# A change to a kernel

A Trainium2 kernel in raw Bass. Each change is traced through the code before it is run; then its result is given, and at the end why.

## The inputs

From the reference program:

~~~python
D_MODEL = 1024
BATCH = 1
SEQ = 256
DEPTH = 2
HEAD_DIM = 64
N_HEADS = D_MODEL // HEAD_DIM
A_HEADS = 4
B_HEADS = 6
C_HEADS = N_HEADS - A_HEADS - B_HEADS
A_WIDTH = A_HEADS * HEAD_DIM
B_WIDTH = B_HEADS * HEAD_DIM
C_WIDTH = C_HEADS * HEAD_DIM
A_QK_DIM = HEAD_DIM // 2
ROPE_THETA = 500000.0
ROPE_FRACTION = 4
DILATED_BRANCHES = ((128, 1), (512, 4), (2048, 16))
DENSE_Q_BLOCK = 128
MOBA_BLOCK = 256
MOBA_TOP_K = 3
MOBA_Q_CHUNK = 16
MEM_LEN = 256
MEM_HEADS = 4
MEM_HEAD_DIM = 64
MEM_WIDTH = MEM_HEADS * MEM_HEAD_DIM
D_FF = 2816
NORM_EPS = 1e-6
NEG_INF = -1e30
POS_OFFSET_MAX = 4096
kernel_name = "hymba_style_diff_dilated_moba_macaron"
_drawn_inputs = setup_inputs
def setup_inputs(seed: int = 0) -> dict:
    key = jax.random.key(seed)
    ks = iter(jax.random.split(key, 40))
    L, D, F = DEPTH, D_MODEL, D_FF
    def nrm(shape, fan_in):
        return jax.random.normal(next(ks), shape, jnp.float32) * fan_in ** -0.5
    def gain(shape):
        return 1.0 + 0.01 * jax.random.normal(next(ks), shape, jnp.float32)
    x = jax.random.normal(next(ks), (BATCH, SEQ, D), jnp.float32)
    mem = jax.random.normal(next(ks), (BATCH, MEM_LEN, D), jnp.float32)
    positions = (jnp.arange(SEQ, dtype=jnp.int32)[None, :]
                 + jax.random.randint(next(ks), (BATCH, 1), 0, POS_OFFSET_MAX, dtype=jnp.int32))
    return {
        "x": x,
        "mem": mem,
        "positions": positions,
        "ffn1_norm": gain((L, D)),
        "ffn1_w_gate": nrm((L, D, F), D),
        "ffn1_w_up": nrm((L, D, F), D),
        "ffn1_w_down": nrm((L, F, D), F),
        "mix_norm": gain((L, D)),
        "w_in": nrm((L, D, 3 * D), D),
        "w_out": nrm((L, D, D), D),
        "diff_lambda_q1": 0.1 * jax.random.normal(next(ks), (L, A_QK_DIM), jnp.float32),
        "diff_lambda_k1": 0.1 * jax.random.normal(next(ks), (L, A_QK_DIM), jnp.float32),
        "diff_lambda_q2": 0.1 * jax.random.normal(next(ks), (L, A_QK_DIM), jnp.float32),
        "diff_lambda_k2": 0.1 * jax.random.normal(next(ks), (L, A_QK_DIM), jnp.float32),
        "diff_subln": gain((L, HEAD_DIM)),
        "memq_norm": gain((L, D)),
        "memkv_norm": gain((L, D)),
        "mem_w_q": nrm((L, D, MEM_WIDTH), D),
        "mem_w_kv": nrm((L, D, 2 * MEM_WIDTH), D),
        "mem_w_o": nrm((L, MEM_WIDTH, D), MEM_WIDTH),
        "ffn2_norm": gain((L, D)),
        "ffn2_w_gate": nrm((L, D, F), D),
        "ffn2_w_up": nrm((L, D, F), D),
        "ffn2_w_down": nrm((L, F, D), F),
        "final_norm": gain((D,)),
    }
def setup_inputs(seed=0):
    import zlib
    import numpy as np
    out = dict(_drawn_inputs(seed))
    spreads = {}
    factors = {'ffn1_norm': 8.0,
     'mix_norm': 5.772,
     'diff_subln': 34.508,
     'memq_norm': 8.0,
     'memkv_norm': 8.0,
     'ffn2_norm': 8.0,
     'final_norm': 32.618}
    for name, (base, spread) in spreads.items():
        noise = np.random.default_rng([zlib.crc32(name.encode()), seed]).standard_normal(out[name].shape)
        drawn = base * np.exp(spread * noise) if base else spread * noise
        out[name] = __import__('jax').numpy.asarray(drawn.astype(out[name].dtype))
    for name, factor in factors.items():
        out[name] = (out[name] * factor).astype(out[name].dtype)
    return out
~~~

## The kernel

This version passes the check below. Parts that the changes do not touch are left out, as marked.

~~~python
import math
from contextlib import ExitStack
import numpy as np
import concourse.bass as bass
from concourse import mybir
F32 = mybir.dt.float32
F32R = mybir.dt.float32r
BF16 = mybir.dt.bfloat16
I32 = mybir.dt.int32
ALU = mybir.AluOpType
ACT = mybir.ActivationFunctionType
AX = mybir.AxisListType
P = 128
D = 1024
SEQ = 256
MEM = 256
DEPTH = 2
FF = 2816
HD = 64
A_HEADS, B_HEADS, C_HEADS = 4, 6, 6
A_MAP = HD // 2
MEM_HEADS = 4
# ... lines 23 to 27 left out
TT = SEQ // P
KC = D // P
PIECE = 1024
RING = 6
RAW = 3
STEPS = FF // 256
HALF = 512
AQ, AK, AV = 0, 256, 512
BQ, BK, BV = 768, 1152, 1536
CQ, CK, CV = 1920, 2304, 2688
BLOCKS = 3 * D // HALF
PLACES = 6
P_FFN = 6 * STEPS
P_MID = 40
P_FFN2 = P_FFN + P_MID
P_LAYER = P_FFN2 + P_FFN
# ... lines 44 to 51 stand in the diff
N_PARAMS = 1 + TT + 4 + 1
N_GAINS = 5
K_CAUSAL, K_DILATED, K_ZERO, K_ID, K_ONE, K_FREQ = 0, 384, 768, 1024, 1152, 1280
K_COLS = K_FREQ + NF
def shape_constants():
    out = np.zeros((P, K_COLS), np.float32)
    for tile, first, keys in ((0, 0, 128), (1, 128, 256)):
        delta = (tile * P + np.arange(P))[:, None] - np.arange(keys)[None, :]
        count = np.zeros(delta.shape)
# ... lines 61 to 63 left out
        out[:, K_DILATED + first:K_DILATED + first + keys] = np.where(
            count > 0, math.sqrt(HD) * np.log(np.maximum(count, 1)), NEG)
    out[:, K_ID:K_ID + P] = np.eye(P)
    out[:, K_ONE:K_ONE + P] = 1.0
    theta = np.float32(ROPE_THETA)
    for at, rot in ((0, ROT), (ROT // 2, ROT_A)):
# ... lines 70 to 93 stand in the diff
        heads = heads_of(group)
        for i in range(len(heads) + 3):
            out = []
            if i < len(heads):
                out.append(("scores", heads[i]))
            if 0 <= i - 2 < len(heads):
# ... lines 100 to 107 stand in the diff
    def put(*parts):
        for x in parts:
            ev.extend(x if isinstance(x, list) else [x])
    def gain(*chunks):
        return [("mem_gain", kc) for kc in chunks]
    def qk(*pairs):
        return [("turn_qk", p) for p in pairs]
# ... lines 115 to 118 left out
    else:
        put(("in", (1, 1)), ("in", (1, 2)), ("in", (1, 3)), ("in", (2, 0)))
    put(("store_in", 1), ("rotate", "a"), gain(0, 1), ("in", (2, 1)), gain(2, 3), ("in", (2, 2)), qk(0, 1),
        gain(4, 5), ("in", (2, 3)), next(a), gain(6, 7), ("in", (3, 0)), ("store_in", 2), next(a))
    for j in range(1, 4):
        put(("in", (3, j)), next(a))
    put(("in", (4, 0)), ("store_in", 3), ("rotate", "b"), next(a), ("in", (4, 1)), next(a), ("in", (4, 2)), qk(2, 3),
        ("in", (4, 3)), next(b), ("in", (5, 0)), ("store_in", 4), qk(4), next(b))
# ... lines 127 to 146 stand in the diff
        heads, part = {}, []
# ... lines 148 to 163 stand in the diff
                count[what] += 1
            part.append((what, arg, n))
        assert piece == layer * P_LAYER + P_FFN2
        layers.append(part)
    return layers, count
def decoder_trunk(nc, t, constants, out):
    layers, count = number_events()
    with ExitStack() as ctx:
        def sb(name, shape, dt=F32):
            return ctx.enter_context(nc.sbuf_tensor(name, shape, dt))
        def sem(name):
            return ctx.enter_context(nc.semaphore(name))
# ... lines 176 to 179 left out
        c_hi = sb("c_hi", [P, KC, SEQ], F32R)
        c_lo = sb("c_lo", [P, KC, SEQ], F32R)
# ... lines 182 to 184 left out
        mem_k = sb("mem_k", [P, 2, MEM])
        mem_q = sb("mem_q", [P, 2, SEQ])
        mem_v = sb("mem_v", [P, TT, MEM_HEADS * HD])
        qkv = sb("qkv", [P, TT, 3 * D])
        qk_cols = sb("qk_cols", [P, 16, SEQ])
        mixed = sb("mixed", [P, TT, D])
        x_in = qkv[:, :, 0:D]
        mem_rows = qkv[:, :, 2 * D:3 * D]
        out_rows = qkv[:, :, 0:D]
        squares = mixed[:, :, :].rearrange("p t (k n) -> p (t k) n", n=SEQ)
# ... lines 195 to 202 stand in the diff
        rot_1 = sb("rot_1", [P, TT, 2 * B_HEADS * ROT])
        rot_2 = sb("rot_2", [P, TT, 2 * B_HEADS * ROT])
        gate = sb("gate", [P, HALF])
# ... lines 206 to 218 left out
        lam = sb("lam", [P, 4, DEPTH, 2])
# ... lines 220 to 224 left out
        sin_h = sb("sin_h", [P, TT, ROT])
        cos_a = sb("cos_a", [P, TT, ROT_A])
        sin_a = sb("sin_a", [P, TT, ROT_A])
# ... lines 228 to 234 stand in the diff
        gains_loaded = sem("gains_loaded")
        x_loaded = [sem(f"x_loaded{i}") for i in range(2)]
        mem_loaded = sem("mem_loaded")
# ... lines 238 to 240 left out
        pieces_used = sem("pieces_used")
# ... lines 242 to 266 left out
        mixed_turned = sem("mixed_turned")
        cols_rounded = sem("cols_rounded")
        cols_split = sem("cols_split")
# ... lines 270 to 275 left out
        rows0_stored = sem("rows0_stored")
        rows1_stored = sem("rows1_stored")
# ... lines 278 to 280 left out
        mem_k_stored = sem("mem_k_stored")
        mem_v_stored = sem("mem_v_stored")
        mem_q_stored = sem("mem_q_stored")
# ... lines 284 to 290 stand in the diff
        mixed_stored = sem("mixed_stored")
        final_loaded = sem("final_loaded")
        out_turned = sem("out_turned")
# ... lines 294 to 297 left out
        def raw(view):
            return view.bitcast(F32)
        def gain_col(layer, which, kc):
            at = (which * DEPTH + layer) * KC + kc
# ... lines 302 to 309 left out
        def last_piece(layer, what, arg):
            return next(n["piece"] for w, a, n in layers[layer] if w == what and a == arg) + 1
        def end_piece(stage):
            layer, which = stage // STAGES, stage % STAGES
            if which == 2:
                return last_piece(layer, "out", KC - 1)
            return layer * P_LAYER + (0, P_FFN, None, P_FFN2)[which]
        def ready_quarter(stage, p):
            if stage == 0:
                return x_turned, p + 1
# ... lines 320 to 325 stand in the diff
            return gain_rows[at:at + DEPTH * KC, :], t[name].rearrange("l (k p) -> (l k) p", p=P)
        owner = {n["map"] + j: n["head"] for part in layers for what, arg, n in part
                 if what == "scores" for j in range(len(arg.maps))}
        place_free = {m: owner[m - PLACES] + 1 for m in owner if m >= PLACES}
        n_heads = count["head"]
        block = ctx.enter_context(nc.Block())
        @block.sync
        def _(sp):
            def load_piece(n, i, source):
                slot = n % RAW
                if n >= RAW:
                    sp.wait_ge(pieces_split, n - RAW + 1 + RING * i)
                sp.dma_start(w_raw[:, slot, :].rearrange("p (k n) -> p k n", n=source.shape[-1]),
                             source).then_inc(weights_loaded[slot], 16)
# ... lines 340 to 391 left out
            sp.wait_ge(applied, n_heads)
# ... lines 393 to 400 left out
        def _(pool):
            count = [0]
            def link(ins):
                count[0] += 1
                ins.then_inc(pool_done, 1)
                pool.wait_ge(pool_done, count[0])
            def load(to, source, signal=params_loaded):
                pool.dma_start(to, source).then_inc(signal, 16)
# ... lines 409 to 418 left out
            def add_squares(stage):
                for p in range(4):
                    pool.wait_ge(x_squared, 4 * stage + p + 1)
                    pool.tensor_tensor(squares[:, 2 * p, :], squares[:, 2 * p, :], squares[:, 2 * p + 1, :],
                                       ALU.add).then_inc(squares_added, 1)
            for layer in range(DEPTH):
                add_squares(STAGES * layer)
                add_squares(STAGES * layer + 1)
                for what, arg, n in layers[layer]:
# ... lines 428 to 431 left out
                    first, heads, wide, rot, cos, sin, blocks = {
# ... lines 433 to 437 left out
                    pool.wait_ge(rows0_stored, layer * BLOCKS + blocks)
                    pool.wait_ge(rows1_stored, layer * BLOCKS + blocks)
# ... lines 440 to 455 left out
        def _(act):
            def prepare(n, i=0, start=False):
                if isinstance(n, int) and not RING <= n < PIECES and not (n < RING and start):
                    return
                slot = n % RING
                act.wait_ge(weights_loaded[n % RAW], 16 * (n // RAW + 1) + 16 * (RING // RAW) * i)
                if n >= RING:
                    act.wait_ge(pieces_used, n - RING + 1 + RING * i)
                act.activation(w_hi[:, slot, :], w_raw[:, n % RAW, :], ACT.Copy).then_inc(pieces_rounded, 1)
# ... lines 465 to 467 left out
            def columns(stage):
                for p in range(4):
                    act.wait_ge(x_updated, 4 * stage + p + 1)
                    if stage < LAST_STAGE:
                        for kc in (2 * p, 2 * p + 1):
                            act.activation(c_hi[:, kc, :], x_cols[:, kc, :], ACT.Copy,
                                           scale=stage_gain(stage, kc)).then_inc(cols_rounded, 1)
# ... lines 475 to 478 left out
            def ffn(f):
# ... lines 480 to 484 left out
                def round_hidden(s, i=0, used=None, to=h_hi):
                    act.wait_ge(hidden_ready, s + 1 + i)
                    if used is not None:
                        act.wait_ge(pieces_used, used + RING * i)
                    act.activation(to[:, :], hidden[:, :], ACT.Copy).then_inc(hidden_rounded, 1)
                ahead(base - 2, 4)
                act.wait_ge(rms_spread, f + 1)
                act.activation(rms_cols[:, :], bank[6][:, 0:SEQ], ACT.Copy).then_inc(rms_cols_ready, 1)
# ... lines 493 to 507 left out
            def middle(layer):
                done = layer * P_LAYER + P_FFN - 2
                for what, arg, n in layers[layer]:
# ... lines 511 to 513 left out
                    if what == "store_in":
                        b = arg
                        act.wait_ge(rms_ready, STAGES * layer + 2)
                        act.wait_ge(pieces_used, last_piece(layer, "in", (b, 3)))
                        act.activation(qkv[:, 0, b * HALF:(b + 1) * HALF], bank[(2 * b) % 4][:, :], ACT.Copy,
                                       scale=rms[:, 3, 0:1]).then_inc(rows0_stored, 1)
                    elif what == "store_k":
                        act.wait_ge(pieces_used, last_piece(layer, "mem_k", 1))
                        act.activation(mem_k[:, :, :], bank[MEM_K][:, :].rearrange("p (k n) -> p k n", k=2),
                                       ACT.Copy).then_inc(mem_k_stored, 1)
                    elif what == "store_q":
                        act.wait_ge(pieces_used, last_piece(layer, "mem_q", 1))
                        act.activation(mem_q[:, :, :], bank[MEM_Q][:, :].rearrange("p (k n) -> p k n", k=2),
                                       ACT.Copy).then_inc(mem_q_stored, 1)
                    elif what == "tables":
# ... lines 529 to 531 left out
                        act.activation(lam[:, 1, :, :], lam[:, 0, :, :], ACT.Exp).then_inc(lambdas_exp, 1)
# ... lines 533 to 538 left out
                    elif what == "turn_mem":
                        act.wait_ge(mem_turned, arg + 1)
                        act.activation(mem_cols[:, 2 * arg:2 * arg + 2, :],
                                       bank[4 + arg % 2][:, :].rearrange("p (k n) -> p k n", k=2),
                                       ACT.Copy).then_inc(mem_cols_ready, 1)
                    elif what == "mem_gain":
                        if arg == 0:
                            act.wait_ge(mem_cols_ready, 4)
                        act.activation(m_hi[:, arg, :], mem_cols[:, arg, :], ACT.Copy,
                                       scale=gain_col(layer, 3, arg)).then_inc(mem_rounded, 1)
                    elif what == "turn_qk":
                        act.wait_ge(qk_turned, n["turn_qk"] + 1)
                        act.activation(qk_cols[:, 2 * arg:2 * arg + 2, :],
# ... lines 552 to 562 stand in the diff
                        for j in range(len(arg.maps)):
                            m = n["map"] + j
                            wide = (128, 256) if arg.group != "m" else (256, 256)
                            act.wait_ge(masked, m + 1)
# ... lines 567 to 575 stand in the diff
                            last.then_inc(exped, 1)
            act.dma_start(const[:, K_ID:K_COLS], constants[:, K_ID:K_COLS]).then_inc(identity_loaded, 16)
            for which in range(2, 5):
                act.dma_start(*gain_load(which)).then_inc(gains_loaded, 16)
            act.wait_ge(gains_turned, 1)
            act.activation(gains[:, :], bank[7][:, 0:10 * KC], ACT.Copy).then_inc(gains_ready, 1)
# ... lines 582 to 596 left out
            for half in range(2):
                at = slice(half * HALF, (half + 1) * HALF)
# ... lines 599 to 601 left out
        def _(dve):
            count = [0]
            def link(ins):
                count[0] += 1
                ins.then_inc(vector_done, 1)
                dve.wait_ge(vector_done, count[0])
            def prepare(n, i=0, start=False):
                if isinstance(n, int) and not RING <= n < PIECES and not (n < RING and start):
                    return
                slot = n % RING
                dve.wait_ge(pieces_rounded, n + 1 + RING * i)
                dve.tensor_tensor(w_lo[:, slot, :], w_raw[:, n % RAW, :], raw(w_hi[:, slot, :]),
                                  ALU.subtract).then_inc(pieces_split, 1)
# ... lines 615 to 633 left out
            def spread(f):
                dve.tensor_scalar(diag[:, 0, :], ident, rms[:, 3, 0:1], None, ALU.mult)
                dve.tensor_scalar(diag[:, 1, :], ident, rms[:, 3, 1:2], None, ALU.mult).then_inc(diag_ready, 1)
            def residual(stage, first=None):
                for p in range(5):
                    if p < 4:
# ... lines 640 to 642 left out
                        if stage:
                            dve.tensor_tensor(x, b, x, ALU.add).then_inc(x_updated, 1)
                        else:
                            dve.tensor_copy(x, b).then_inc(x_updated, 1)
                    if p and first is not None:
# ... lines 648 to 651 left out
                        for k in (2 * q, 2 * q + 1):
                            dve.wait_ge(cols_rounded, first + k + 1)
                            dve.scalar_tensor_tensor(c_lo[:, k, :], x_cols[:, k, :], stage_gain(stage, k),
                                                     raw(c_hi[:, k, :]), ALU.mult,
                                                     ALU.subtract).then_inc(cols_split, 1)
                        if stage == 0 and q < RAW:
                            prepare(q, start=True)
            def ffn(f):
                base = ffn_piece(f)
                s0 = f * STEPS
                def scale_gate(s, used, i=0):
                    dve.wait_ge(pieces_used, used + RING * i)
                    dve.tensor_tensor(gate[:, :].rearrange("p (c n) -> p c n", c=2),
                                      bank[GATE][:, :].rearrange("p (c n) -> p c n", c=2),
                                      rms_cols[:, :].unsqueeze(1).broadcast_to([P, 2, SEQ]),
                                      ALU.mult).then_inc(gates_scaled, 1)
                def multiply(s, used, i=0):
                    dve.wait_ge(gates_active, s + 1 + i)
                    dve.scalar_tensor_tensor(gate[:, :].rearrange("p (c n) -> p c n", c=2),
                                             gate[:, :].rearrange("p (c n) -> p c n", c=2), 0.5,
                                             rms_cols[:, :].unsqueeze(1).broadcast_to([P, 2, SEQ]),
                                             ALU.mult, ALU.mult).then_inc(gates_weighted, 1)
                    dve.wait_ge(pieces_used, used + RING * i)
                    dve.wait_ge(gates_weighted, s + 1 + i)
                    dve.tensor_tensor(hidden[:, :], bank[UP][:, :], gate[:, :], ALU.mult).then_inc(hidden_ready, 1)
                def split_hidden(s, i=0, hi=h_hi, lo=h_lo):
                    dve.wait_ge(hidden_rounded, s + 1 + i)
                    dve.tensor_tensor(lo[:, :], hidden[:, :], raw(hi[:, :]),
                                      ALU.subtract).then_inc(hidden_split, 1)
# ... lines 681 to 698 left out
                scale_gate(s0 + STEPS - 1, n + 2)
                ahead(n, 3)
                multiply(s0 + STEPS - 1, n + 4)
# ... lines 702 to 708 stand in the diff
                link(dve.tensor_reduce(rms_a[:, 0, :], sq_a[:, :, :, :].rearrange("p t h d -> p (t h) d"),
                                       AX.X, ALU.add))
                rsqrt(rms_a[:, 3, :], rms_a[:, 0, :], rms_a[:, 0, :], rms_a[:, 2, :], HD, None)
                flat = out_a[:, :, :, :].rearrange("p t h d -> p (t h) d")
                factor = rms_a[:, 3, :].unsqueeze(2).broadcast_to([P, TT * A_HEADS, HD])
                link(dve.tensor_tensor(flat, flat, factor, ALU.mult))
                g = subln[:, layer, :].unsqueeze(1).broadcast_to([P, A_HEADS, HD])
                for tt in range(TT):
                    last = dve.tensor_tensor(mixed[:, tt, 0:A_HEADS * HD].rearrange("p (h d) -> p h d", d=HD),
                                             out_a[:, tt, :, :], g, ALU.mult)
                last.then_inc(mixed_stored, 1)
            def middle(layer):
                done = layer * P_LAYER + P_FFN - 2
                for what, arg, n in layers[layer]:
# ... lines 723 to 725 left out
                    if what == "store_in":
                        b = arg
                        dve.wait_ge(pieces_used, last_piece(layer, "in", (b, 3)))
                        dve.tensor_scalar(qkv[:, 1, b * HALF:(b + 1) * HALF], bank[(2 * b + 1) % 4][:, :],
                                          rms[:, 3, 1:2], None, ALU.mult).then_inc(rows1_stored, 1)
                    elif what == "store_v":
                        dve.wait_ge(pieces_used, last_piece(layer, "mem_v", 1))
                        dve.tensor_copy(mem_v[:, :, :], bank[MEM_V][:, :].rearrange("p (k n) -> p k n", k=2))\
                           .then_inc(mem_v_stored, 1)
# ... lines 735 to 745 left out
                    elif what == "mem_gain":
                        dve.wait_ge(mem_rounded, layer * KC + arg + 1)
                        dve.scalar_tensor_tensor(m_lo[:, arg, :], mem_cols[:, arg, :], gain_col(layer, 3, arg),
                                                 raw(m_hi[:, arg, :]), ALU.mult, ALU.subtract).then_inc(mem_split, 1)
                    elif what == "norm":
                        norm(STAGES * layer + arg)
                        if arg == 2:
                            link(dve.tensor_scalar(rms_scaled[:, :], rms[:, 3, :], -HD ** -0.5, None, ALU.mult))
# ... lines 754 to 765 stand in the diff
                            dve.wait_ge(scored, m + 1)
                            if m >= PLACES:
                                dve.wait_ge(probs_turned, place_free[m])
                            wide = (128, 256) if arg.group != "m" else (256, 256)
                            at = 0
                            for tt in range(TT):
                                if arg.group == "m":
                                    mask, scale = const[:, K_ZERO:K_ZERO + 256], rms_scaled[:, tt:tt + 1]
                                else:
                                    mask = const[:, arg.mask + at:arg.mask + at + wide[tt]]
# ... lines 776 to 781 left out
                    elif what == "turn":
                        h = n["head"]
                        dve.wait_ge(probs_turned, h + 1)
                        if h >= 2:
# ... lines 786 to 819 stand in the diff
                freq = const[:, K_FREQ:K_FREQ + NF]
                for tt in range(TT):
                    for part in range(2):
                        last = dve.tensor_scalar(angle[:, 0, part, tt, :], freq, pos_f[:, tt:tt + 1], None, ALU.mult)
# ... lines 824 to 879 left out
            for half in range(2):
                dve.wait_ge(out_turned, half + 1)
                at = slice(half * HALF, (half + 1) * HALF)
# ... lines 883 to 888 left out
            for half in range(2):
                at = slice(half * HALF, (half + 1) * HALF)
                dve.tensor_scalar(out_rows[:, 1, at], out_rows[:, 1, at], rms[:, 3, 1:2], None,
                                  ALU.mult).then_inc(out1_ready, 1)
        @block.tensor
        def _(pe):
            reader = {}
            def claim(b):
                if b in reader:
                    pe.wait_ge(*reader[b])
# ... lines 899 to 907 left out
            def signal(ins, c, closing):
                if c == KC - 1:
                    ins.then_inc(pieces_used, 1)
# ... lines 911 to 924 left out
            def ffn(f, cols_at):
                base = ffn_piece(f)
                s0 = f * STEPS
                def columns(n, b, i=0, wait_cols=False, halves=(0, 1)):
                    for half in halves:
                        slot = (n + half) % RING
                        pe.wait_ge(pieces_split, n + half + 1 + RING * i)
                        for k in range(4):
                            kc = 4 * half + k
                            if wait_cols:
                                pe.wait_ge(cols_split, cols_at + kc + 1)
                            for fc in range(2):
                                at = k * 256 + fc * P
# ... lines 938 to 940 left out
                        last.then_inc(pieces_used, 1)
                def down(n, s, first, final, i=0, hi=h_hi, lo=h_lo):
# ... lines 943 to 946 left out
                    for half in range(2):
                        slot = (n + half) % RING
                        pe.wait_ge(pieces_split, n + half + 1 + RING * i)
                        for c in range(KC):
                            at = c % 2 * SEQ
# ... lines 952 to 983 left out
            def half_product(n, half, b, lhs, rhs, ready):
# ... lines 985 to 991 left out
                last.then_inc(pieces_used, 1)
            def full_product(n, kc, first, final):
                pe.wait_ge(pieces_split, n + 1)
                for c in range(KC):
                    if first and c % 2 == 0:
                        claim(c // 2)
                    at = c % 2 * SEQ
# ... lines 999 to 1001 left out
            def middle(layer):
                c0 = layer * T_LAYER
                for what, arg, n in layers[layer]:
                    if what == "in":
# ... lines 1006 to 1008 left out
                        for k in range(2):
                            if b == 0:
                                pe.wait_ge(cols_split, c0 + T_MIX + 2 * j + k + 1)
# ... lines 1012 to 1017 left out
                        last.then_inc(pieces_used, 1)
# ... lines 1019 to 1023 left out
                    elif what == "turn_mem":
# ... lines 1025 to 1027 left out
                        for k in range(2):
                            for tt in range(TT):
                                at = k * 256 + tt * P
# ... lines 1031 to 1034 left out
                    elif what == "mem_k":
                        slot = n["piece"] % RING
                        if arg == 0:
                            claim(MEM_K)
                        half_product(n["piece"], arg, MEM_K, lambda k, kc, j: w(slot, k * 256 + j * P, k * 256 + (j + 1) * P),
                                     lambda k, kc, j: (m_hi[:, kc, :], m_lo[:, kc, :]),
                                     lambda kc: (mem_split, layer * KC + kc + 1))
                        reader[MEM_K] = (mem_k_stored, layer + 1)
# ... lines 1043 to 1054 stand in the diff
                            claim(MEM_Q)
                        half_product(n["piece"], arg, MEM_Q, lambda k, kc, j: w(slot, k * 256 + j * P, k * 256 + (j + 1) * P),
                                     lambda k, kc, j: col(kc, 0, SEQ),
# ... lines 1058 to 1081 stand in the diff
                        claim(b)
                        for k in range(2):
                            blk = 2 * arg + k
                            first = blk * P if blk < 4 else (BQ + (blk - 4) * P if blk < 10 else CQ + (blk - 10) * P)
                            for tt in range(TT):
                                at = k * 256 + tt * P
# ... lines 1088 to 1090 left out
                    elif what == "scores":
# ... lines 1092 to 1095 left out
                        elif not mem:
                            pe.wait_ge(qk_stored, layer * 8 + max(kb for _, kb, _, _ in arg.maps) // 2 + 1)
                        for j, (qb, kb, p0, ps) in enumerate(arg.maps):
# ... lines 1099 to 1101 left out
                            at = 0
                            for tt in range(TT):
                                keys = 256 if mem else (tt + 1) * P
                                q, k = (mem_q, mem_k) if mem else (qk_cols, qk_cols)
                                last = pe.matmul(bank[b][:, at:at + keys], q[p0:p0 + ps, qb, tt * P:(tt + 1) * P],
                                                 k[p0:p0 + ps, kb, 0:keys], start=True, stop=True)
                                at += keys
                            last.then_inc(scored, 1)
# ... lines 1110 to 1149 stand in the diff
                    pe.wait_ge(gains_loaded, 16 * N_GAINS)
                    pe.transpose(bank[7][:, 0:10 * KC], gain_rows[:, :], const[0:10 * KC, K_ID:K_ID + 10 * KC])\
                      .then_inc(gains_turned, 1)
                    reader[7] = (gains_ready, 1)
                pe.wait_ge(x_loaded[p // 2], 16)
                for k in range(2):
                    for tt in range(TT):
                        at = k * 256 + tt * P
# ... lines 1158 to 1184 left out
def kernel(**inputs):
# ... lines 1186 to 1189 left out
    def add(name, a):
# ... lines 1191 to 1199 left out
~~~

## The check

Each version is built for the chip and then run in the instruction-level simulator with its race detector on. The run must end, and the outputs must be finite and agree with the reference within bounds. A version can fail by a data race, a semaphore race, a deadlock, NaN or inf, wrong values, a read of memory that it has not written, or a refusal by the build. The simulator fills memory that was never written with NaN and refuses most reads of bytes that still belong to an earlier tile.

## Change 1, to the kernel above

~~~diff
--- before.py
+++ after.py
@@ -44,8 +44,6 @@
 PIECES = DEPTH * P_LAYER
 STAGES = 4
 LAST_STAGE = STAGES * DEPTH
-MIXED_PAIRS = 5
-BATCHES = 6
 T_FFN1, T_MIX, T_OUT, T_MQ, T_MO, T_FFN2, T_LAYER = 0, 8, 16, 24, 32, 34, 42
 ROT, ROT_A = HD // 4, A_MAP // 4
 NF = ROT // 2 + ROT_A // 2
@@ -70,24 +68,24 @@
         out[:, K_FREQ + at:K_FREQ + at + rot // 2] = theta ** (-np.arange(0, rot, 2, dtype=np.float32) / np.float32(rot))
     return out
 class Head:
-    def __init__(self, group, h, maps, v_col, mask, batch, slot, last):
+    def __init__(self, group, h, maps, v_col, mask, chunk):
         self.group, self.h, self.maps, self.v_col, self.mask = group, h, maps, v_col, mask
-        self.batch, self.slot, self.last = batch, slot, last
+        self.chunk = chunk
 def heads_of(group):
     out = []
     if group == "a":
         for h in range(A_HEADS):
             maps = [((2 * h + j) // 4, 2 + (2 * h + j) // 4, 32 * ((2 * h + j) % 4), 32) for j in (0, 1)]
-            out.append(Head(group, h, maps, AV + h * HD, K_CAUSAL, 4, h, h == 3))
+            out.append(Head(group, h, maps, AV + h * HD, K_CAUSAL, h // 2))
     elif group in "bc":
         q0, k0, v0 = (4, 7, BV) if group == "b" else (10, 13, CV)
         mask = K_DILATED if group == "b" else K_CAUSAL
         for h in range(B_HEADS):
             out.append(Head(group, h, [(q0 + h // 2, k0 + h // 2, 64 * (h % 2), 64)],
-                            v0 + h * HD, mask, 3, h % 3, h % 3 == 2))
+                            v0 + h * HD, mask, (2 if group == "b" else 5) + h // 2))
     else:
         for h in range(MEM_HEADS):
-            out.append(Head(group, h, [(h // 2, h // 2, 64 * (h % 2), 64)], h * HD, K_ZERO, 4, h, h == 3))
+            out.append(Head(group, h, [(h // 2, h // 2, 64 * (h % 2), 64)], h * HD, K_ZERO, KC - 2 + h // 2))
     return out
 def middle_events(layer):
     def steps(group):
@@ -100,8 +98,10 @@
                 out.append(("turn", heads[i - 2]))
             if 0 <= i - 3 < len(heads):
                 out.append(("apply", heads[i - 3]))
-            if group == "a" and 0 <= i - 1 < len(heads):
-                out.append(("combine", heads[i - 1]))
+            if 0 <= i - 1 < len(heads):
+                out.append(("normalise", heads[i - 1]))
+            if group != "a" and 0 <= i - 3 < len(heads) and (i - 3) % 2:
+                out.append(("chunk", heads[i - 3]))
             yield out
     a, b, c, m = (steps(g) for g in "abcm")
     ev = []
@@ -127,20 +127,20 @@
     for j in range(1, 4):
         put(("in", (5, j)), next(b))
     put(("mem_k", 0), ("store_in", 5), ("rotate", "c"), next(b), ("turn_mixed", 0), ("mem_k", 1), next(b), ("out", 0),
-        ("store_k", 0), next(b), ("out", 1), qk(5, 6), next(b), ("turn_mixed", 1), next(c), ("out", 2), qk(7),
-        next(c), ("out", 3), next(c), next(c), next(c), next(c), ("turn_mixed", 2), next(c), ("out", 4), next(c),
-        ("out", 5), next(c), ("turn_mixed", 3), ("out", 6), ("out", 7))
+        ("store_k", 0), next(b), ("out", 1), qk(5, 6), next(b), ("out", 2), next(c), qk(7), ("out", 3), next(c),
+        next(c), next(c), ("out", 4), next(c), next(c), ("out", 5), next(c), next(c), next(c), ("out", 6),
+        ("out", 7))
     put(("residual", 2), ("mem_v", 0), ("mem_q", 0), ("norm", 2), ("mem_q", 1), ("store_q", 0), next(m),
         ("mem_v", 1), next(m), ("store_v", 0))
     for x in m:
         put(x)
-    put(("turn_mixed", 4), ("mem_o", 0), ("mem_o", 1))
+    put(("mem_o", 0), ("mem_o", 1))
     assert not list(a) + list(b) + list(c)
     return ev
 PIECE_EVENTS = ("in", "out", "mem_k", "mem_v", "mem_q", "mem_o")
-CLOSING = (("out", KC - 1), ("mem_o", 1))
+CLOSING = (("out", KC - 1), ("mem_o", 1), ("mem_q", 1))
 def number_events():
-    count = {"head": 0, "map": 0, "batch": 0, "turn_qk": 0, "turn_mixed": 0}
+    count = {"head": 0, "map": 0, "turn_qk": 0, "chunk": 0}
     layers = []
     for layer in range(DEPTH):
         piece = layer * P_LAYER + P_FFN
@@ -148,16 +148,16 @@
         events = middle_events(layer)
         for what, arg in events:
             if what == "scores":
-                heads[arg.group, arg.h] = {k: count[k] for k in ("head", "map", "batch")}
+                heads[arg.group, arg.h] = {k: count[k] for k in ("head", "map", "chunk")}
                 count["head"] += 1
                 count["map"] += len(arg.maps)
-                count["batch"] += arg.last
+                count["chunk"] += arg.group != "a" and arg.h % 2
         for what, arg in events:
             n = {}
             if what in PIECE_EVENTS:
                 n = {"piece": piece}
                 piece += 1
-            elif what in ("scores", "turn", "apply", "combine"):
+            elif what in ("scores", "turn", "apply", "normalise", "chunk"):
                 n = heads[arg.group, arg.h]
             elif what in count:
                 n = {what: count[what]}
@@ -195,8 +195,8 @@
         probs = sb("probs", [P, PLACES, HALF])
         probs_t = sb("probs_t", [P, 2, HALF])
         bias = sb("bias", [P, PLACES, TT])
-        sums = sb("sums", [P, 2, TT, 4, 2])
-        recips = sb("recips", [P, 2, TT, 4, 2])
+        sums = sb("sums", [P, PLACES, TT])
+        recips = sb("recips", [P, PLACES, TT])
         out_a = sb("out_a", [P, TT, A_HEADS, HD])
         sq_a = sb("sq_a", [P, TT, A_HEADS, HD])
         rms_a = sb("rms_a", [P, 4, TT * A_HEADS])
@@ -228,7 +228,7 @@
         ident = const[:, K_ID:K_ID + P]
         bank = [ctx.enter_context(nc.psum_tensor(f"bank{i}", [P, HALF], F32)) for i in range(8)]
         GATE, UP = 4, 5
-        MEM_K, MEM_V, MEM_Q = 1, 7, 0
+        MEM_K, MEM_V, MEM_Q, TURN_A = 1, 7, 0, 4
         OUT_BANKS = ((4, 5), (7, 0))
         params_loaded = sem("params_loaded")
         identity_loaded = sem("identity_loaded")
@@ -284,7 +284,7 @@
         scored = sem("scored")
         masked = sem("masked")
         exped = sem("exped")
-        combined = sem("combined")
+        normalised = sem("normalised")
         probs_turned = sem("probs_turned")
         probs_stored = sem("probs_stored")
         applied = sem("applied")
@@ -320,6 +320,12 @@
             if p < 3:
                 return quarter_done, 3 * (stage - 1) + p + 1
             return pieces_used, end_piece(stage)
+        def result(chunk):
+            at = chunk % 2 * SEQ
+            return bank[7][:, at:at + SEQ]
+        def chunk_split(layer, arg):
+            first = T_MO - (KC - 2) if arg.group == "m" else T_OUT
+            return layer * T_LAYER + first + arg.chunk + 1
         def gain_load(which):
             name = ("ffn1_norm", "mix_norm", "memq_norm", "memkv_norm", "ffn2_norm")[which]
             at = which * DEPTH * KC
@@ -552,11 +558,13 @@
                                        bank[4 + n["turn_qk"] % 2][:, :].rearrange("p (k n) -> p k n", k=2),
                                        ACT.Copy).then_inc(qk_stored, 1)
                     elif what == "turn_mixed":
-                        act.wait_ge(mixed_turned, n["turn_mixed"] + 1)
-                        p = min(arg, 3)
-                        act.activation(c_hi[:, 2 * p:2 * p + 2, :],
-                                       bank[4 + n["turn_mixed"] % 2][:, :].rearrange("p (k n) -> p k n", k=2),
+                        act.wait_ge(mixed_turned, layer + 1)
+                        act.activation(c_hi[:, 0:2, :], bank[TURN_A][:, :].rearrange("p (k n) -> p k n", k=2),
                                        ACT.Copy).then_inc(cols_rounded, 2)
+                    elif what == "chunk":
+                        act.wait_ge(pieces_used, last_piece(layer, *(("mem_q", 1) if arg.group == "m" else ("in", (5, 3)))))
+                        act.wait_ge(applied, n["head"] + 1)
+                        act.activation(c_hi[:, arg.chunk, :], result(n["chunk"]), ACT.Copy).then_inc(cols_rounded, 1)
                     elif what == "residual":
                         columns(STAGES * layer + arg)
                     elif what == "scores":
@@ -567,9 +575,7 @@
                             at = 0
                             for tt in range(TT):
                                 view = probs[:, m % PLACES, at:at + wide[tt]]
-                                total = sums[:, n["batch"] % 2, tt, arg.slot, j:j + 1]
-                                if tt == 0 and j == 0 and arg.slot == 0 and n["batch"] >= 2:
-                                    act.wait_ge(mixed_stored, n["batch"] - 1)
+                                total = sums[:, m % PLACES, tt:tt + 1]
                                 last = act.activation(view, view, ACT.Exp, scale=-1.0,
                                                       bias=bias[:, m % PLACES, tt:tt + 1], accum_out=total)
                                 at += wide[tt]
@@ -702,7 +708,7 @@
                 ahead(n + 3, 1)
                 split_hidden(s0 + STEPS - 1, hi=last_hi, lo=last_lo)
                 ahead(n + 4, 2)
-            def finish_a(layer, n):
+            def finish_a(layer):
                 b = bank[7][:, :].rearrange("p (t h d) -> p t h d", t=TT, h=A_HEADS)
                 link(dve.tensor_copy(out_a[:, :, :, :], b))
                 link(dve.tensor_tensor(sq_a[:, :, :, :], out_a[:, :, :, :], out_a[:, :, :, :], ALU.mult))
@@ -754,12 +760,14 @@
                     elif what == "residual":
                         residual(STAGES * layer + arg, layer * T_LAYER + T_MQ)
                     elif what == "turn_mixed":
-                        first = layer * T_LAYER + (T_MO if arg == 4 else T_OUT + 2 * arg)
-                        dve.wait_ge(cols_rounded, first + 2)
-                        p = min(arg, 3)
-                        b = bank[4 + n["turn_mixed"] % 2][:, :].rearrange("p (k n) -> p k n", k=2)
-                        dve.tensor_tensor(c_lo[:, 2 * p:2 * p + 2, :], b, raw(c_hi[:, 2 * p:2 * p + 2, :]),
+                        dve.wait_ge(cols_rounded, layer * T_LAYER + T_OUT + 2)
+                        b = bank[TURN_A][:, :].rearrange("p (k n) -> p k n", k=2)
+                        dve.tensor_tensor(c_lo[:, 0:2, :], b, raw(c_hi[:, 0:2, :]),
                                           ALU.subtract).then_inc(cols_split, 2)
+                    elif what == "chunk":
+                        dve.wait_ge(cols_rounded, chunk_split(layer, arg))
+                        dve.tensor_tensor(c_lo[:, arg.chunk, :], result(n["chunk"]), raw(c_hi[:, arg.chunk, :]),
+                                          ALU.subtract).then_inc(cols_split, 1)
                     elif what == "scores":
                         for j in range(len(arg.maps)):
                             m = n["map"] + j
@@ -786,34 +794,31 @@
                             dve.wait_ge(applied, h - 1)
                         wide = 384 if arg.group != "m" else 512
                         dve.tensor_copy(probs_t[:, h % 2, 0:wide], bank[6][:, 0:wide]).then_inc(probs_stored, 1)
-                    elif what == "combine":
-                        combine(arg, n, layer)
-                    elif what == "apply" and arg.last:
+                    elif what == "normalise" and arg.group == "a":
+                        combine(n, layer)
+                    elif what == "normalise":
+                        normalise(arg, n)
+                    elif what == "apply" and arg.group == "a" and arg.h == A_HEADS - 1:
                         dve.wait_ge(applied, n["head"] + 1)
-                        if arg.group == "a":
-                            finish_a(layer, n)
-                            continue
-                        nh, half = arg.batch, n["batch"] % 2
-                        dve.wait_ge(exped, n["map"] + 1)
-                        link(dve.reciprocal(recips[:, half, :, 0:nh, 0], sums[:, half, :, 0:nh, 0]))
-                        first = {"b": 256, "c": 640, "m": 0}[arg.group] + (arg.h - nh + 1) * HD
-                        for tt in range(TT):
-                            last = dve.tensor_tensor(
-                                mixed[:, tt, first:first + nh * HD].rearrange("p (h d) -> p h d", d=HD),
-                                bank[7][:, tt * nh * HD:(tt + 1) * nh * HD].rearrange("p (h d) -> p h d", d=HD),
-                                recips[:, half, tt, 0:nh, 0].unsqueeze(2).broadcast_to([P, nh, HD]), ALU.mult)
-                        last.then_inc(mixed_stored, 1)
-            def combine(arg, n, layer):
-                m, half, s = n["map"], n["batch"] % 2, arg.slot
-                dve.wait_ge(exped, m + 2)
-                link(dve.reciprocal(recips[:, half, :, s, :], sums[:, half, :, s, :]))
-                link(dve.tensor_scalar(recips[:, half, :, s, 1], recips[:, half, :, s, 1], lam[:, 3, layer, 0:1],
-                                       None, ALU.mult))
-                for tt, (a, b) in enumerate(((0, 128), (128, 384))):
-                    p1, p2 = probs[:, m % PLACES, a:b], probs[:, (m + 1) % PLACES, a:b]
-                    link(dve.tensor_scalar(p2, p2, recips[:, half, tt, s, 1:2], None, ALU.mult))
-                    last = dve.scalar_tensor_tensor(p1, p1, recips[:, half, tt, s, 0:1], p2, ALU.mult, ALU.add)
-                last.then_inc(combined, 1)
+                        finish_a(layer)
+            def combine(n, layer):
+                a = n["map"] % PLACES
+                dve.wait_ge(exped, n["map"] + 2)
+                link(dve.reciprocal(recips[:, a:a + 2, :], sums[:, a:a + 2, :]))
+                link(dve.tensor_scalar(recips[:, a + 1, :], recips[:, a + 1, :], lam[:, 3, layer, 0:1], None, ALU.mult))
+                for tt, at in enumerate((slice(0, 128), slice(128, 384))):
+                    p1, p2 = probs[:, a, at], probs[:, a + 1, at]
+                    link(dve.tensor_scalar(p2, p2, recips[:, a + 1, tt:tt + 1], None, ALU.mult))
+                    last = dve.scalar_tensor_tensor(p1, p1, recips[:, a, tt:tt + 1], p2, ALU.mult, ALU.add)
+                last.then_inc(normalised, 1)
+            def normalise(arg, n):
+                a = n["map"] % PLACES
+                dve.wait_ge(exped, n["map"] + 1)
+                link(dve.reciprocal(recips[:, a, :], sums[:, a, :]))
+                split = 256 if arg.group == "m" else 128
+                for tt, at in enumerate((slice(0, split), slice(split, split + 256))):
+                    last = dve.tensor_scalar(probs[:, a, at], probs[:, a, at], recips[:, a, tt:tt + 1], None, ALU.mult)
+                last.then_inc(normalised, 1)
             def angles():
                 dve.wait_ge(params_loaded, 16 * N_PARAMS)
                 link(dve.tensor_copy(pos_f[:, :], pos[:, :]))
@@ -1043,12 +1048,13 @@
                     elif what == "mem_v":
                         slot = n["piece"] % RING
                         if arg == 0:
-                            claim(MEM_V)
+                            claim(7)
+                            claim((7, 1))
                         half_product(n["piece"], arg, MEM_V,
                                      lambda k, kc, j: (m_hi[:, kc, j * P:(j + 1) * P], m_lo[:, kc, j * P:(j + 1) * P]),
                                      lambda k, kc, j: w(slot, k * 256, (k + 1) * 256),
                                      lambda kc: (mem_split, layer * KC + kc + 1))
-                        reader[MEM_V] = (mem_v_stored, layer + 1)
+                        reader[7] = reader[7, 1] = (mem_v_stored, layer + 1)
                     elif what == "mem_q":
                         slot = n["piece"] % RING
                         if arg == 0:
@@ -1058,24 +1064,22 @@
                                      lambda kc: (cols_split, c0 + T_MQ + kc + 1))
                         reader[MEM_Q] = (mem_q_stored, layer + 1)
                     elif what == "out":
-                        pe.wait_ge(cols_split, c0 + T_OUT + arg // 2 * 2 + 2)
+                        pe.wait_ge(cols_split, c0 + T_OUT + max(arg, 1) + 1)
                         full_product(n["piece"], arg, arg == 0, arg == KC - 1)
                     elif what == "mem_o":
-                        pe.wait_ge(cols_split, c0 + T_MO + 2)
+                        pe.wait_ge(cols_split, c0 + T_MO + arg + 1)
                         full_product(n["piece"], KC - 2 + arg, arg == 0, arg == 1)
                     elif what == "residual":
                         updates(STAGES * layer + arg)
                     elif what == "turn_mixed":
-                        b = 4 + n["turn_mixed"] % 2
-                        pe.wait_ge(mixed_stored, layer * BATCHES + (1, 3, 4, 5, 6)[arg])
-                        claim(b)
+                        pe.wait_ge(mixed_stored, layer + 1)
+                        claim(TURN_A)
                         for k in range(2):
-                            first = (2 * (arg % 4) + k) * P
                             for tt in range(TT):
                                 at = k * 256 + tt * P
-                                last = pe.transpose(bank[b][:, at:at + P], mixed[:, tt, first:first + P], ident)
+                                last = pe.transpose(bank[TURN_A][:, at:at + P], mixed[:, tt, k * P:(k + 1) * P], ident)
                         last.then_inc(mixed_turned, 1)
-                        reader[b] = (cols_split, c0 + (T_MO if arg == 4 else T_OUT + 2 * arg) + 2)
+                        reader[TURN_A] = (cols_split, c0 + T_OUT + 2)
                     elif what == "turn_qk":
                         pe.wait_ge(rotated, layer * 3 + {0: 1, 1: 1, 2: 2, 3: 2, 4: 2}.get(arg, 3))
                         b = 4 + n["turn_qk"] % 2
@@ -1110,40 +1114,51 @@
                             reader[b] = (masked, m + 1)
                     elif what == "turn":
                         h, m = n["head"], n["map"]
-                        if arg.group == "a":
-                            pe.wait_ge(combined, layer * A_HEADS + arg.h + 1)
-                        else:
-                            pe.wait_ge(exped, m + 1)
+                        pe.wait_ge(normalised, h + 1)
                         claim(6)
                         for k in range(4 if arg.group == "m" else 3):
-                            last = pe.transpose(bank[6][:, k * P:(k + 1) * P], probs[:, m % PLACES, k * P:(k + 1) * P], ident)
+                            to = k // 2 + 2 * (k % 2) if arg.group == "m" else k
+                            last = pe.transpose(bank[6][:, to * P:(to + 1) * P],
+                                                probs[:, m % PLACES, k * P:(k + 1) * P], ident)
                         last.then_inc(probs_turned, 1)
                         reader[6] = (probs_stored, h + 1)
                     elif what == "apply":
                         h = n["head"]
                         pe.wait_ge(probs_stored, h + 1)
-                        if arg.slot == 0:
-                            claim(7)
-                            if arg.group == "m":
-                                pe.wait_ge(mem_v_stored, layer + 1)
-                            else:
-                                stored = layer * BLOCKS + {"a": 2, "b": 4, "c": 6}[arg.group]
-                                pe.wait_ge(rows0_stored, stored)
-                                pe.wait_ge(rows1_stored, stored)
-                        for tt in range(TT):
-                            at = (tt * arg.batch + arg.slot) * HD
-                            if arg.group == "m":
-                                terms = [(2 * tt, 0), (2 * tt + 1, 1)]
-                            else:
+                        if arg.group == "m":
+                            pe.wait_ge(mem_v_stored, layer + 1)
+                        elif arg.h == 0:
+                            stored = layer * BLOCKS + {"a": 2, "b": 4, "c": 6}[arg.group]
+                            pe.wait_ge(rows0_stored, stored)
+                            pe.wait_ge(rows1_stored, stored)
+                        if arg.group == "a":
+                            if arg.h == 0:
+                                claim(7)
+                                claim((7, 1))
+                            for tt in range(TT):
+                                at = (tt * A_HEADS + arg.h) * HD
                                 terms = [(0, 0)] if tt == 0 else [(1, 0), (2, 1)]
-                            for k, (blk, vt) in enumerate(terms):
-                                v = mem_v if arg.group == "m" else qkv
-                                last = pe.matmul(bank[7][:, at:at + HD], probs_t[:, h % 2, blk * P:(blk + 1) * P],
-                                                 v[:, vt, arg.v_col:arg.v_col + HD],
-                                                 start=k == 0, stop=k == len(terms) - 1)
-                        last.then_inc(applied, 1)
-                        if arg.last:
-                            reader[7] = (mixed_stored, n["batch"] + 1)
+                                for k, (blk, vt) in enumerate(terms):
+                                    last = pe.matmul(bank[7][:, at:at + HD], probs_t[:, h % 2, blk * P:(blk + 1) * P],
+                                                     qkv[:, vt, arg.v_col:arg.v_col + HD],
+                                                     start=k == 0, stop=k == len(terms) - 1)
+                            last.then_inc(applied, 1)
+                            if arg.h == A_HEADS - 1:
+                                reader[7] = reader[7, 1] = (mixed_stored, layer + 1)
+                        else:
+                            half = 7 if n["chunk"] % 2 == 0 else (7, 1)
+                            if arg.h % 2 == 0:
+                                claim(half)
+                            p0 = HD * (arg.h % 2)
+                            to = result(n["chunk"])[p0:p0 + HD, :]
+                            v = mem_v if arg.group == "m" else qkv
+                            pe.matmul(to, v[:, 0, arg.v_col:arg.v_col + HD], probs_t[:, h % 2, 0:SEQ],
+                                      start=True, stop=False, skip_group_check=True)
+                            late = 0 if arg.group == "m" else P
+                            pe.matmul(to[:, late:SEQ], v[:, 1, arg.v_col:arg.v_col + HD],
+                                      probs_t[:, h % 2, SEQ:2 * SEQ - late],
+                                      start=False, stop=True, skip_group_check=True).then_inc(applied, 1)
+                            reader[half] = (cols_split, chunk_split(layer, arg))
             pe.wait_ge(identity_loaded, 16)
             for p in range(4):
                 if p == 2:
~~~

### Trace

1. Hunks in order.
   - Constants: `MIXED_PAIRS` and `BATCHES` go.
   - `Head`: `batch`, `slot`, `last` become `chunk` (b 2..4, c 5..7, m 6..7; a 0..1).
   - `steps`: `combine` becomes `normalise` for every group, and a `chunk` event follows each odd b, c or m head.
   - Event list: only one `turn_mixed` remains; the `out` and `next(c)` order changes.
   - `CLOSING` gains `("mem_q", 1)`; the `chunk` counter replaces `batch`.
   - `sums` and `recips` become [P, 6, 2]; `TURN_A` is bank 4; semaphore `normalised` replaces `combined`.
   - `result` gives one 256-column half of bank 7; `chunk_split` gives a count for `cols_rounded` and `cols_split`.
   - ACT and DVE: `turn_mixed` writes c_hi/c_lo chunks 0 and 1; `chunk` splits a bank 7 half into c_hi/c_lo.
   - DVE: `combine` and `normalise` scale `probs` in place.
   - PE: claims of 7 and (7, 1), new waits for `out` and `mem_o`, block reorder in `turn`, transposed product in `apply`.

2. Generators first. `steps("b")` yields 6 + 3 = 9 lists. In the event list, `next(b)` stands after `("in", (4, 3))` (i=0) and after `qk(4)` (i=1). `for j in range(1, 4): put(("in", (5, j)), next(b))` gives i=2, 3, 4. The next `put` gives i=5 before `("turn_mixed", 0)`, then i=6, 7, 8. That totals 9, as the assert demands. Group a has 2+3+2 = 7 steps, and c has 1+3+2+3 = 9. The left-out lines therefore hold none of these calls.

3. Contents of b's steps.
   - i=4: scores(4), turn(2), apply(1), normalise(3), then chunk of head 1, since i-3 = 1 is odd.
   - i=5: scores(5), turn(3), apply(2), normalise(4).
   The chunk event of b head 1 therefore stands before `("mem_k", 0)`, `("store_in", 5)`, `("rotate", "c")`, all of i=5, and `("turn_mixed", 0)`.

4. `probs` in place: does `turn` read raw exponentials? PE waits `normalised, h + 1`; each head of every group increments it once, on DVE in head order. For b head 3, `normalise` waits `exped, n["map"] + 1` and writes both row tiles, and its last write signals. The wait closes the read. The two tiles write disjoint columns.

5. `sums` slot reuse: slot m % 6 is written again by map m + 6. ACT waits `masked, m + 1`, and DVE masks map m + 6 after the earlier normalise in its own program, whose `link` on the reciprocal waits for completion. That closes the reuse without the removed `mixed_stored` wait.

6. Product shapes. For b, `to` is 64 partitions at p0 = 0 or 64, 256 columns. Blocks 0 and 1 of `probs_t` are (tile 0, keys 0) and (tile 1, keys 0); `[0:SEQ]` covers both queries. The second matmul takes columns 256:384, block 2, into queries 128:256. For m, `to = k // 2 + 2 * (k % 2)` maps k = 0, 1, 2, 3 to 0, 2, 1, 3, so 0:256 is keys 0 and 256:512 is keys 1. Does `start=True` spoil another open group? The Trainium skill's PSUM page limits the clear to the written quadrants of the bank; the even and odd heads use different quadrants, and the other half is already summed. Values close.

7. Bank 7 halves: may PE write one half while ACT reads the other? Claims cover only the same half. In group c, i=4 gives chunk(1) and i=5 gives apply(2), with no `out` between. The waits of apply(2) are `probs_stored` of head 2 and the older half's `cols_split`; turn(3) needs normalise(3). DVE does all of that before its chunk(1). ACT's read and DVE's subtract of that half are not shown to be ordered against the write. The PSUM page counts a bank × quadrant, not an address, as the collision unit. This is a possible bank conflict, dependent on timing.

8. `cols_rounded` counts in layer 0. Before the first chunk the two stages of `columns` have given 8 + 8 = 16 = `T_OUT`. The ACT program reaches b head 1's chunk first: it adds 1, giving 17. `turn_mixed` adds 2 only later, giving 19. What does DVE wait for? `dve.wait_ge(cols_rounded, chunk_split(layer, arg))` with `first + arg.chunk + 1` = 16 + 2 + 1 = 19. The target assumes that chunks 0 and 1 were rounded before chunk 2, but the event order puts them after it.

9. Does ACT reach `turn_mixed` while DVE stands at this wait? Before it, ACT must run i=5: scores(5) of group b. There `act.wait_ge(masked, m + 1)` waits for the mask of head 5. That mask belongs to the DVE `scores` branch, after `dve.wait_ge(scored, m + 1)`, and DVE's scores(5) is at i=5, behind the stalled chunk of i=4. The increment itself lies in left-out lines of that branch, but the printed DVE branch is the one that reads `scored` and applies the mask.

10. Cycle: DVE at chunk 2 needs count 19; ACT needs `masked` of head 5 to get to `turn_mixed`; `masked` needs DVE past chunk 2. Could another increment of `cols_rounded` fill the gap? After `turn_mixed`, the next printed sources, the later chunks and then `columns` at `("residual", 2)`, come later in ACT's program. The layer constants agree: 16 + 2 + 6 = 24 = `T_MQ`. No spare increments exist.

11. Other chunks, briefly. Chunks 3 and 4 at i=6 and i=8 follow `turn_mixed`, and the counts 20 and 21 match. c gives 22 to 24, and m gives `T_MO` + 1 and + 2. The pieces waits (`in (5, 3)`, `mem_q 1`) precede their chunks in the event list. Only b's first chunk is out of order.

12. Ranking. The bank 7 overlap of step 7 depends on timing; at the first chunk, ACT reads as soon as head 1 is applied, while PE has mem_k to do before head 2. The cycle of step 10 holds on every schedule, in layer 0, before any c head. The forecast is a deadlock with DVE waiting for 19 while ACT can give only 17.

Verdict before the run: it deadlocks (chance of passing: 3 in 100).

### Result

The version failed with a data race.

~~~text
PsumBankConflict: PSUM bank conflict (core 0): PE WRITE(bank7) and the earlier Activation READ(bank7) both use PSUM bank 7, partitions 0-31, and nothing orders them: the earlier instruction is Activation instruction #200 and engine PE is only synchronized with Activation instructions through #197.
Prior Instruction I-959 : ACT Activation wait:S[applied]>=6 out=[dt.float32r@c_hi_set+512:[[2048, 128], [1, 256]]] in=[dt.float32@bank7_set:[[512, 128], [1, 256]], 0, 1, 0] func=ActivationFunctionType.Copy  update:S[cols_rounded]++1
Current Instruction I-4592 :  PE Matmult wait:S[mixed_stored]>=1 out=[dt.float32@bank7_set+256:[[512, 64], [1, 256]]] in=[dt.float32@probs_t_set:[[1024, 128], [1, 256]], dt.float32@qkv_set+1664:[[6144, 128], [1, 64]]] start_tensor_calc=True stop_tensor_calc=False tile_size=(128, 64) tile_position=(0, 0) 
~~~

## Trying a fix

Step 7 found this fault: instruction #200 is ACT's chunk read of columns 0:256 after `applied` 6 (b head 1); PE's +256 write is b head 2, whose `(7, 1)` claim awaits only `mixed_stored`. The whole bank needs one claim. The deadlock of steps 8 to 10 is mended too.

~~~diff
--- before.py
+++ after.py
@@ -125,7 +125,8 @@
     put(("in", (4, 0)), ("store_in", 3), ("rotate", "b"), next(a), ("in", (4, 1)), next(a), ("in", (4, 2)), qk(2, 3),
         ("in", (4, 3)), next(b), ("in", (5, 0)), ("store_in", 4), qk(4), next(b))
-    for j in range(1, 4):
+    for j in range(1, 3):
         put(("in", (5, j)), next(b))
-    put(("mem_k", 0), ("store_in", 5), ("rotate", "c"), next(b), ("turn_mixed", 0), ("mem_k", 1), next(b), ("out", 0),
+    put(("in", (5, 3)), ("turn_mixed", 0), next(b))
+    put(("mem_k", 0), ("store_in", 5), ("rotate", "c"), next(b), ("mem_k", 1), next(b), ("out", 0),
         ("store_k", 0), next(b), ("out", 1), qk(5, 6), next(b), ("out", 2), next(c), qk(7), ("out", 3), next(c),
         next(c), next(c), ("out", 4), next(c), next(c), ("out", 5), next(c), next(c), next(c), ("out", 6),
@@ -1050,10 +1051,9 @@
                         if arg == 0:
                             claim(7)
-                            claim((7, 1))
                         half_product(n["piece"], arg, MEM_V,
                                      lambda k, kc, j: (m_hi[:, kc, j * P:(j + 1) * P], m_lo[:, kc, j * P:(j + 1) * P]),
                                      lambda k, kc, j: w(slot, k * 256, (k + 1) * 256),
                                      lambda kc: (mem_split, layer * KC + kc + 1))
-                        reader[7] = reader[7, 1] = (mem_v_stored, layer + 1)
+                        reader[7] = (mem_v_stored, layer + 1)
                     elif what == "mem_q":
                         slot = n["piece"] % RING
@@ -1135,5 +1135,4 @@
                             if arg.h == 0:
                                 claim(7)
-                                claim((7, 1))
                             for tt in range(TT):
                                 at = (tt * A_HEADS + arg.h) * HD
@@ -1145,9 +1144,8 @@
                             last.then_inc(applied, 1)
                             if arg.h == A_HEADS - 1:
-                                reader[7] = reader[7, 1] = (mixed_stored, layer + 1)
+                                reader[7] = (mixed_stored, layer + 1)
                         else:
-                            half = 7 if n["chunk"] % 2 == 0 else (7, 1)
                             if arg.h % 2 == 0:
-                                claim(half)
+                                claim(7)
                             p0 = HD * (arg.h % 2)
                             to = result(n["chunk"])[p0:p0 + HD, :]
@@ -1159,5 +1157,5 @@
                                       probs_t[:, h % 2, SEQ:2 * SEQ - late],
                                       start=False, stop=True, skip_group_check=True).then_inc(applied, 1)
-                            reader[half] = (cols_split, chunk_split(layer, arg))
+                            reader[7] = (cols_split, chunk_split(layer, arg))
             pe.wait_ge(identity_loaded, 16)
             for p in range(4):
~~~

Each even head now waits until DVE, and before it ACT, has read the previous chunk; neither read needs that head, so no cycle arises. `turn_mixed` stands after the last `in` piece and before b's chunk of head 1, so `cols_rounded` runs 18, then 19. b still yields nine steps. The risk lies in left-out bank choices and prefetch lines, and in a further fault hidden so far; a pass is likelier than not. Chance of passing: 77 in 100.

The patched version passed the check.

The run confirms that the patched version passes in the simulator; it was not run on a chip. It cures both faults, but no run tested the `turn_mixed` move or the claims alone. The forecast's "Each even head" is too wide: b head 0 follows `mixed_stored`, m head 0 `mem_v_stored`, and a's head 2 makes no claim. Given up is filling one half while the other is read; `result` still alternates, now without need.

## Why change 1 failed

The deciding rule, in the Trainium skill's PSUM page, is that the conflict unit is bank × quadrant, not address. Accesses by two engines to disjoint columns of one bank therefore need an order wherever they share a quadrant. Before the change, one `claim(7)` at `arg.slot == 0` covered the whole bank; for the b and c batches it waited for the previous batch's `mixed_stored`.

The second fault has its own rule: a cumulative count names an event only if the increments come in the order that the count assumes. `chunk_split` assumes chunks 0 and 1 first. The old code had `turn_mixed` run in that same order.

On a chip, overlapping accesses raise `PSUM_COLLISION` and can return wrong data; `mem_k` between this pair may keep them apart in time (not run). The failing version's event order would also hang a chip.

The trace in hindsight. Step 7 found the hazard but tied it to group c, and step 12 set aside the first pair: "while PE has mem_k to do before head 2". That takes work in between for an order. Running `claim(half)` for b head 2 would have shown a wait on `mixed_stored` alone.

Step 12 also ranked the cycle first without following PE past the stall. DVE stops at b head 1's chunk, after `turn` of head 2 and `normalise` of head 3 in the same step. PE therefore has what its `turn` of head 3 and `apply` of head 2 need. The waits of `mem_k` and `scores` before them rest partly on left-out lines, but the message shows that PE reached the racing write. The missing order holds on every schedule too.

Steps 8 to 10 recount correctly. Their deadlock is a second real fault by the code, but no run showed it, because the race was reported first. The patched version lacks it.

To carry over. When a PSUM bank is split into column halves with separate guards, check each half's writes against the other half's readers on the same quadrants. Where a deadlock is found too, follow the other engines to where they actually stop before ranking it first.
